# A change to a kernel

A Trainium2 kernel in Tile. Each change is traced through the code before it is run; then its result is given, and at the end why.

## The inputs

From the reference program:

~~~python
D_MODEL = 2048
BATCH = 1
SEQ = 512
DEPTH = 2
GRID_W = 64
CTX_LEN = 256
D_MIX = D_MODEL
D_CONV = D_MIX // 4
D_ATTN = D_MIX // 2
D_POOL = D_MIX // 4
N_HEADS = 8
V_DIM = D_ATTN // N_HEADS
QK_DIM = V_DIM // 2
ATTN_SCALE = QK_DIM ** -0.5
Q_BLOCK = 128
CONV_W = 3
POOL_WINDOWS = (2, 4, 8, 16)
N_POOL_GROUPS = 4
POOL_GROUP = D_POOL // N_POOL_GROUPS
ROPE_THETA = 10000.0
LN_EPS = 1e-5
RMS_EPS = 1e-5
DEEPNORM_ALPHA = (2 * DEPTH) ** 0.25
DEEPNORM_BETA = (8 * DEPTH) ** -0.25
SPLIT_SIZES = (D_CONV, D_CONV, D_CONV, D_CONV, D_ATTN, D_ATTN, D_ATTN, D_ATTN, D_POOL, D_POOL)
SPLIT_POINTS = tuple(int(s) for s in np.cumsum(SPLIT_SIZES)[:-1])
D_IN = sum(SPLIT_SIZES)
ATT_K_OFF = 4 * D_CONV + D_ATTN
ATT_V_END = 4 * D_CONV + 3 * D_ATTN
DEPTH_2 = 1
D_MIX_2 = D_MODEL
HEAD_DIM = 64
D_ATTN_2 = D_MIX_2 // 2
D_CONV_2 = D_MIX_2 - D_ATTN_2
N_Q_HEADS = D_ATTN_2 // HEAD_DIM
N_KV_HEADS = 4
GQA_GROUP = N_Q_HEADS // N_KV_HEADS
D_KV = N_KV_HEADS * HEAD_DIM
def setup_inputs(seed=0):
    out = dict(first_inputs(seed))
    for name, value in second_inputs(seed + 1).items():
        if name != "x":
            out[name + "_2"] = value
    return out
def setup_inputs(seed=0):
    import zlib
    import numpy as np
    out = dict(_drawn_inputs(seed))
    spreads = {}
    factors = {'ctx': 4.619,
     'b_mod': 6.473,
     'lam_q1': 8.0,
     'lam_k1': 8.0,
     'lam_q2': 8.0,
     'lam_k2': 8.0,
     'subln_g': 52.34,
     'pool_scale': 58.128,
     'sinks_2': 21.111,
     'rel_bias_2': 3.016}
    for name, (base, spread) in spreads.items():
        noise = np.random.default_rng([zlib.crc32(name.encode()), seed]).standard_normal(out[name].shape)
        drawn = base * np.exp(spread * noise) if base else spread * noise
        out[name] = __import__('jax').numpy.asarray(drawn.astype(out[name].dtype))
    for name, factor in factors.items():
        out[name] = (out[name] * factor).astype(out[name].dtype)
    return out
~~~

## The kernel

This version passes the check below. Parts that the changes do not touch are left out, as marked.

~~~python
import itertools
import math
from contextlib import ExitStack
import numpy as np
import concourse.bass as bass
import concourse.tile as tile
from concourse import mybir
from concourse._compat import with_exitstack
from concourse.masks import make_identity
F32 = mybir.dt.float32
F32R = mybir.dt.float32r
BF16 = mybir.dt.bfloat16
AF = mybir.ActivationFunctionType
ALU = mybir.AluOpType
AX = mybir.AxisListType
PSUM = bass.MemoryType.PSUM
DRAM = bass.MemoryType.DRAM
KT = 16
NL = 512
NCX = 256
NT = NL + NCX
D = 2048
LN_EPS = 1e-5
ALPHA_1 = 4.0 ** 0.25
ALPHA_2 = 2.0 ** 0.25
KORDER = (4, 5, 6, 7, 8, 9, 10, 11, 0, 1, 12, 13, 2, 14, 15, 3)
SWAP16 = [(j + 16) % 32 for j in range(32)]
PK = {}
_o = 0
for _n, _w in (
    ("b_mod0", 48), ("b_mod1", 48), ("b_ada", 48), ("ln_g0", 16), ("ln_g1", 16), ("ln_b0", 16),
    ("ln_b1", 16), ("conv_w0", 12), ("conv_w1", 12), ("subln0", 1), ("subln1", 1), ("psc0", 4),
    ("psc1", 4), ("cw2", 248), ("cb2", 8), ("clg2", 8), ("clb2", 8), ("bpw2", 8),
# ... lines 34 to 36 left out
PACK_W = _o
PACK_1 = PK["cw2"][0]
@with_exitstack
def mixer_stack_kernel(ctx: ExitStack, tc: tile.TileContext, a: dict, out: bass.AP):
    nc = tc.nc
    const = ctx.enter_context(tc.tile_pool(name="const", bufs=1))
    wp = ctx.enter_context(tc.tile_pool(name="wp", bufs=1))
    cp = ctx.enter_context(tc.tile_pool(name="cp", bufs=1))
    pp = ctx.enter_context(tc.tile_pool(name="pp", bufs=1, space=PSUM))
    dp = ctx.enter_context(tc.tile_pool(name="dp", bufs=1, space=DRAM))
    def pool(name, side):
        return tc.tile_pool(name=name, bufs=1, side=side, reuse_waits="tile")
    def ps_m(w=512):
        return pp.tile([128, w], F32, name="ps_m", tag="m", bufs=4)
    def ps_s():
        return pp.tile([128, 2, 512], F32, name="ps_s", tag="s", bufs=1)
    def ps_t():
        return pp.tile([128, 512], F32, name="ps_t", tag="t", bufs=1)
    def ps_v():
        return pp.tile([128, 512], F32, name="ps_v", tag="v", bufs=1)
    ident = const.tile([128, 128], F32, name="ident")
    make_identity(nc, ident)
    ones_f = wp.tile([128, 128], F32, name="ones_f", tag="wraw", bufs=4)
    nc.vector.memset(ones_f, 1.0 / 1024.0)
    ones_r = const.tile([128, 128], F32R, name="ones_r")
    nc.vector.tensor_copy(ones_r, ones_f)
    eps_t = const.tile([128, 1], F32, name="eps_t")
    nc.vector.memset(eps_t, LN_EPS)
    nhalf = const.tile([128, 1], F32, name="nhalf")
    nc.vector.memset(nhalf, -0.5)
    mone = const.tile([128, 1], F32, name="mone")
    nc.vector.memset(mone, -1.0)
    pk = const.tile([128, PACK_1], F32, name="pk")
    late = {}
    def P(name):
        o, w = PK[name]
        if o >= PACK_1:
            return late["pack"][:, o - PACK_1:o - PACK_1 + w]
        return pk[:, o:o + w]
    sink = const.tile([128, 16], F32, name="sink")
    rope_c = const.tile([128, NL], F32, name="rope_c")
    rope_s = const.tile([128, NL], F32, name="rope_s")
    subg, neglam, psc = [], [], []
    def derive_constants():
        lamv = wp.tile([128, 512], F32, name="lamv", tag="wraw", bufs=4)
        nc.sync.dma_start(lamv, a["lamv"].partition_broadcast(128))
        nc.sync.dma_start(sink, a["sinks"].partition_broadcast(128))
        for l in range(2):
            lam_init = 0.8 - 0.6 * math.exp(-0.3 * l)
            s = const.tile([128, 1], F32, name=f"subg{l}")
            nc.vector.tensor_scalar(s, P(f"subln{l}"), (1.0 - lam_init) * 0.5, None, op0=ALU.mult)
            subg.append(s)
            dots = const.tile([128, 2], F32, name=f"dots{l}")
# ... lines 90 to 95 left out
            ex = const.tile([128, 2], F32, name=f"lex{l}")
            nc.scalar.activation(ex, dots, AF.Exp)
            ng = const.tile([128, 1], F32, name=f"neglam{l}")
# ... lines 99 to 101 left out
            p = const.tile([128, 4], F32, name=f"psc{l}")
# ... lines 103 to 106 left out
    Yd = [dp.tile([128, NT], F32, name=f"yd{k}") for k in range(KT)]
    Zd = [dp.tile([128, D], F32, name=f"zd{t}") for t in range(6)]
    Gd = {n: dp.tile([1, D], F32, name=f"gd_{n}") for n in ("l0", "c0", "l1", "s", "sh_l", "sh_c")}
    EARLY = ((0, 0), (0, 1), (0, 2), (1, 0))
    PUd = {e: dp.tile([128, NT], F32, name=f"pud{e[0]}{e[1]}") for e in EARLY}
    GATES = (52, 53, 54, 55, 12, 13, 14, 15)
    PGd = [dp.tile([128, NT], F32, name=f"pgd{g}") for g in range(8)]
    def sub_lo(lo, src, hi, eng):
        eng.tensor_tensor(lo, src, hi.bitcast(F32), op=ALU.subtract)
    lo_plan = {"cycle": "P", "n": 0}
    def lo_engine():
        c = lo_plan["cycle"]
        lo_plan["n"] += 1
        return nc.gpsimd if c[lo_plan["n"] % len(c)] == "P" else nc.vector
    def load_chunk(*srcs, narrow=None):
        n = 1 if narrow else 2
        hi, lo = (
            narrow.tile([128, 512], F32R, name=f"n{x}", tag=f"n{x}", bufs=2) if narrow else
            wp.tile([128, 1024], F32R, name=f"w{x}", tag=f"w{x}", bufs=3) for x in ("hi", "lo")
        )
        for i in range(n):
            sl = slice(i * 512, (i + 1) * 512)
            raw = wp.tile([128, 512], F32, name="wraw", tag="wraw", bufs=4)
# ... lines 130 to 133 left out
    def mm3(targets, whi, wlo, first, last):
        for p, (w, part) in enumerate(((whi, 0), (whi, 1), (wlo, 0))):
            for ps, mv in targets:
                nc.tensor.matmul(ps, w, mv[part], start=(first and p == 0), stop=(last and p == 2))
    def operands(*parts, c0=0):
        return lambda k: [(ps, tuple(t[k][:, i, c0:c0 + ps.shape[-1]] for i in (0, 1))) for ps, t in parts]
    side = {"steps": iter(()), "n": 0, "late": 800}
    def along(steps, n):
        side["steps"], side["n"] = steps, n
    def advance(n):
        with tc.high_priority(offset=-side["late"]):
            for _ in range(n):
                next(side["steps"], None)
    def finish():
        advance(10 ** 4)
        side["n"] = 0
    class Unit:
        pass
    def unit_steps(w, n, movs):
        ch = None
        for k in range(KT):
            c, i = divmod(k, 8)
            if i == 0:
                ch = load_chunk(w[n, c])
            hi, lo = (t[:, i * 128:(i + 1) * 128] for t in ch)
            mm3(movs(k), hi, lo, k == 0, k == KT - 1)
    def unit(w, n, H, Hc=None):
        u = Unit()
        u.lat, u.cx = ps_m(), None
        parts = [(u.lat, H)]
        if Hc is not None:
            u.cx = ps_m(NCX)
            parts.append((u.cx, Hc))
        unit_steps(w, n, operands(*parts))
        advance(side["n"])
        return u
    def side_units(n, zero=None):
        us = [Unit() for _ in range(n)]
        cs = ps_s()
        if zero is None:
            narrow = (cs[:, 0, :NCX], cs[:, 1, :NCX], ps_t()[:, :NCX], ps_v()[:, :NCX])
        else:
            narrow = [cs[:, i // 2, (i % 2) * NCX:(i % 2 + 1) * NCX] for i in range(4)] + [ps_v()[:, :NCX]]
            for b in range(2):
                nc.tensor.matmul(cs[:, b], zero[:, :128], zero, start=True, stop=False)
        for i, u in enumerate(us):
            u.lat = ps_m() if i < 4 else ps_t()
            u.cx = narrow[i]
            u.shared = zero is not None and i < 4
        us[0].close = cs if zero is not None else None
        return us
    def side_steps(w, ns, us, H, Hc, k, ch, xp=None, zero=None):
# ... lines 186 to 201 left out
        if k == KT - 1 and us[0].close is not None:
            for b in range(2):
                nc.tensor.matmul(us[0].close[:, b], zero[:, :128], zero, start=False, stop=True)
    def silu2(dst, src, tmp):
        nc.scalar.activation(tmp, src, AF.Tanh, scale=0.5)
        nc.vector.scalar_tensor_tensor(dst, tmp, 1.0, src, op0=ALU.add, op1=ALU.mult)
    mods = {}
    def load_cvec(xp, i, tag):
        c = xp.tile([128, D], F32, name=f"ca{i}", tag=tag)
        for h in range(2):
            sl = slice(h * 1024, (h + 1) * 1024)
            nc.sync.dma_start(c[:, sl], a["cc"][i, sl].partition_broadcast(128))
        return c
    def silu_cvec(xp, c):
        t = xp.tile([128, 2, 512], F32, name="cth", tag="gjunk", bufs=1)
        for h in range(4):
            sl = slice(h * 512, (h + 1) * 512)
            nc.scalar.activation(t[:, h % 2], c[:, sl], AF.Tanh, scale=0.5)
            nc.vector.scalar_tensor_tensor(c[:, sl], t[:, h % 2], 1.0, c[:, sl], op0=ALU.add, op1=ALU.mult)
    def cvecs(xp, *idx):
        cs = [load_cvec(xp, i, f"ca{n}") for n, i in enumerate(idx)]
        for c in cs:
            silu_cvec(xp, c)
        return cs
    def new_mod(name):
        mods[name] = const.tile([128, 48], F32, name=f"mod_{name}")
    def load_gemv(xp, src, bufs):
        wm = xp.tile([128, D], F32, name="wm", tag="wm", bufs=bufs)
        nc.sync.dma_start(wm, src)
        return wm
    def dot(xp, wm, ca, dst, scale=0.5, last=False, split=False):
        if last and split:
            nc.gpsimd.tensor_tensor(wm, wm, ca, op=ALU.mult)
            nc.scalar.activation(wm, wm, AF.Copy, scale=scale, accum_out=dst)
        else:
            pr = wm if last else xp.tile([128, D], BF16, name="gjunk", tag="gjunk", bufs=1)
            nc.vector.scalar_tensor_tensor(pr, wm, scale, ca, op0=ALU.mult, op1=ALU.mult, accum_out=dst)
    def gemv(xp, src, vecs, wm_bufs=2, split=False):
        wm = load_gemv(xp, src, wm_bufs)
        for i, (ca, name, bias, n) in enumerate(vecs):
            dst = mods[name][:, n:n + 1]
            dot(xp, wm, ca, dst, last=i == len(vecs) - 1, split=split)
            nc.vector.tensor_tensor(dst, dst, P(bias)[:, n:n + 1], op=ALU.add)
    def mod_row(name, c0, dst):
        tp = ps_t()
        nc.tensor.transpose(tp[:16, :128], mods[name][:, c0:c0 + 16], ident)
        row = const.tile([16, 128], F32, name="grow", tag="gpart", bufs=1)
        nc.vector.tensor_copy(row, tp[:16, :128])
        nc.sync.dma_start(Gd[dst][0].rearrange("(r c) -> r c", r=16), row)
    def fold(name, g, b):
        m = mods[name]
        G = const.tile([128, 16], F32, name=f"G_{name}")
        B = const.tile([128, 16], F32, name=f"B_{name}")
        nc.vector.tensor_scalar(G, m[:, 16:32], 1.0, None, op0=ALU.add)
        nc.vector.tensor_tensor(B, G, b, op=ALU.mult)
        nc.vector.tensor_tensor(B, B, m[:, 0:16], op=ALU.add)
        nc.vector.tensor_tensor(G, G, g, op=ALU.mult)
        return G, B
    def rope(tp, dst, ps):
        sh = tp.tile([128, NL], F32, name="rsh", tag="rsh", bufs=1)
        nc.vector.stream_shuffle(sh, ps, SWAP16)
        nc.vector.tensor_tensor(dst, ps, rope_c, op=ALU.mult)
        nc.gpsimd.tensor_tensor(sh, sh, rope_s, op=ALU.mult)
        nc.gpsimd.tensor_tensor(dst, dst, sh, op=ALU.add)
    def evict_q(ap_, u, T):
        qr = ap_.tile([128, NT], F32, name="qr", tag="qr", bufs=1)
        rope(ap_, qr[:, :NL], u.lat)
        if u.cx is not None:
            nc.scalar.copy(qr[:, NL:], u.cx)
        Q0 = ap_.tile([128, T], F32R, name="Q0", tag="Q0", bufs=2)
        Q1 = ap_.tile([128, T], F32R, name="Q1", tag="Q1", bufs=2)
        nc.scalar.copy(Q0[0:64, :T], qr[0:64, :T])
        nc.scalar.copy(Q1[64:128, :T], qr[64:128, :T])
        sub_lo(Q0[64:128, :T], qr[0:64, :T], Q0[0:64, :T], nc.vector)
        sub_lo(Q1[0:64, :T], qr[64:128, :T], Q1[64:128, :T], nc.vector)
        return Q0, Q1
    def evict_k(ap_, u):
        kr = ap_.tile([128, NT], F32, name="qr", tag="qr", bufs=1)
        rope(ap_, kr[:, NCX:], u.lat)
        nc.scalar.copy(kr[:, :NCX], u.cx)
        KH0 = ap_.tile([128, NT], F32R, name="KH0", tag="KH0", bufs=1)
        KH1 = ap_.tile([128, NT], F32R, name="KH1", tag="KH1", bufs=1)
        KL = ap_.tile([128, NT], F32R, name="KL", tag="KL", bufs=1)
        nc.scalar.copy(KH0[0:64], kr[0:64])
        nc.scalar.copy(KH1[64:128], kr[64:128])
        nc.vector.tensor_copy(KH0[64:128], kr[0:64])
        nc.vector.tensor_copy(KH1[0:64], kr[64:128])
        sub_lo(KL[0:64], kr[0:64], KH0[0:64], nc.vector)
        sub_lo(KL[64:128], kr[64:128], KH1[64:128], nc.vector)
        return KH0, KH1, KL
    def evict_v(ap_, u, vT):
        nc.scalar.copy(vT[:, NCX:], u.lat)
        nc.scalar.copy(vT[:, :NCX], u.cx)
        Vh = ap_.tile([128, 6, 128], F32R, name="Vh", tag="Vh", bufs=1)
        Vl = ap_.tile([128, 6, 128], F32R, name="Vl", tag="Vl", bufs=1)
        for r in range(2):
            tp = ps_t()
            for i in range(3):
                kt = 3 * r + i
                nc.tensor.transpose(tp[:, i * 128:(i + 1) * 128], vT[:, kt * 128:(kt + 1) * 128], ident)
            tv = tp[:, :384].rearrange("p (k d) -> p k d", k=3)
            nc.scalar.copy(Vh[:, 3 * r:3 * r + 3], tv)
            nc.vector.tensor_tensor(
                Vl[:, 3 * r:3 * r + 3], tv, Vh[:, 3 * r:3 * r + 3].bitcast(F32), op=ALU.subtract
            )
        return Vh, Vl
    def attend(ap_, l, h, Q, K, V, SG, T):
        Q0, Q1 = Q
        KH0, KH1, KL = K
        Vh, Vl = V
        for qp in range(T // 256):
            nkt = 6 if qp < 2 else 2
            nk = nkt * 128
            ncol = nk // 2 if nkt == 6 else nk
            nch = nk // ncol
            aTh = ap_.tile([128, 6, 256], F32R, name="aTh", tag="aTh", bufs=1)
            aTl = ap_.tile([128, 6, 256], F32R, name="aTl", tag="aTl", bufs=1)
            for qi in range(2):
                q0 = qp * 256 + qi * 128
                es, ds = [], []
                for m, (Qm, KHm, r0) in enumerate(((Q0, KH0, 0), (Q1, KH1, 64))):
                    ps = ps_s()
                    for c in range(nch):
                        o = ps[:, c, :ncol]
                        nc.tensor.matmul(
                            o, Qm[:, q0:q0 + 128], KHm[:, c * ncol:(c + 1) * ncol], start=True, stop=False
                        )
                        nc.tensor.matmul(
                            o, Qm[r0:r0 + 64, q0:q0 + 128], KL[r0:r0 + 64, c * ncol:(c + 1) * ncol],
                            start=False, stop=True,
                        )
                    sv = ps[:, :nch, :ncol]
                    mx = ap_.tile([128, 1], F32, name="mx", tag="mx", bufs=4)
                    nc.vector.reduce_max(mx, sv, axis=AX.XY)
                    nb = ap_.tile([128, 1], F32, name="nb", tag="nb", bufs=4)
                    nc.vector.tensor_scalar(nb, mx, -0.125, None, op0=ALU.mult)
                    e = ap_.tile([128, NT], F32, name=f"E{m}", tag=f"E{m}", bufs=2 - m)
                    d = ap_.tile([128, 1], F32, name="dn", tag="dn", bufs=4)
                    nc.scalar.activation(
                        e[:, :nk].rearrange("p (c n) -> p c n", c=nch), sv, AF.Exp, bias=nb, scale=0.125,
                        accum_out=d,
                    )
                    r = ap_.tile([128, 1], F32, name="rd", tag="rd", bufs=4)
                    nc.vector.reciprocal(r, d)
                    es.append(e)
                    ds.append(r)
                nc.vector.tensor_tensor(ds[1], ds[1], neglam[l], op=ALU.mult)
                E0, E1 = (e[:, :nk] for e in es)
                nc.vector.tensor_scalar(E1, E1, ds[1], None, op0=ALU.mult)
                nc.vector.scalar_tensor_tensor(E0, E0, ds[0], E1, op0=ALU.mult, op1=ALU.add)
                for r in range((nkt + 2) // 3):
                    n = min(3, nkt - 3 * r)
                    tp = ps_t()
                    for i in range(n):
                        kt = 3 * r + i
                        nc.tensor.transpose(tp[:, i * 128:(i + 1) * 128], E0[:, kt * 128:(kt + 1) * 128], ident)
                    tv = tp[:, :n * 128].rearrange("p (k d) -> p k d", k=n)
                    dh = aTh[:, 3 * r:3 * r + n, qi * 128:(qi + 1) * 128]
                    dl = aTl[:, 3 * r:3 * r + n, qi * 128:(qi + 1) * 128]
                    nc.scalar.copy(dh, tv)
                    nc.vector.tensor_tensor(dl, tv, dh.bitcast(F32), op=ALU.subtract)
            ov = ps_v()
            o = ov[:, :256]
            for kt in range(nkt):
                for p, (v, t) in enumerate(((Vh, aTh), (Vh, aTl), (Vl, aTh))):
                    nc.tensor.matmul(
                        o, v[:, kt], t[:, kt], start=(kt == 0 and p == 0), stop=(kt == nkt - 1 and p == 2)
                    )
            y = SG[:, qp * 256:(qp + 1) * 256]
            nc.vector.scalar_tensor_tensor(y, o, subg[l], y, op0=ALU.mult, op1=ALU.mult)
            o2 = ap_.tile([128, 256], F32, name="o2", tag="o2", bufs=1)
            nc.scalar.square(o2, o)
            o2h = ap_.tile([128, 256], F32R, name="o2h", tag="o2h", bufs=1)
            o2l = ap_.tile([128, 256], F32R, name="o2l", tag="o2l", bufs=1)
            nc.vector.tensor_copy(o2h, o2)
            sub_lo(o2l, o2, o2h, nc.vector)
            msv = ps_v()
            ms = msv[:, :256]
            nc.tensor.matmul(ms, ones_r, o2h, start=True, stop=False)
            nc.tensor.matmul(ms, ones_r, o2l, start=False, stop=True)
            if qp == 0:
                rt = ap_.tile([128, 512], F32, name="rt", tag="rt", bufs=1)
                nc.scalar.copy(rt[:, :256], ms)
                continue
            r = slice(256, 512) if qp == 1 else slice(0, 256)
            nc.scalar.copy(rt[:, r], ms)
            n = 512 if qp == 1 else 256
            nc.scalar.activation(rt[:, :n], rt[:, :n], AF.Sqrt, bias=eps_t, scale=8.0)
            for i in range(n // 256):
                q0 = (0, 256)[i] if qp == 1 else 512
                ri = rt[:, i * 256:(i + 1) * 256]
                y = SG[:, q0:q0 + 256]
                nc.vector.reciprocal(ri, ri)
                nc.vector.tensor_tensor(y, y, ri, op=ALU.mult)
            o = 0 if qp == 1 else 512
            nc.sync.dma_start(Yd[4 + h][:, o:o + n], SG[:, o:o + n])
    def attention(ap_, l, w, H, Hc, started=None):
        cx = Hc if l == 0 else None
        T = NT if l == 0 else NL
        for h in range(8):
            if h == 0 and started:
                uq, uk, uv, ug = started
            else:
                uq = unit(w, 16 + h, H, cx)
            Q = evict_q(ap_, uq, T)
            if not (h == 0 and started):
                uk = unit(w, 24 + h, H, Hc)
            K = evict_k(ap_, uk)
            if not (h == 0 and started):
                uv = unit(w, 32 + h, H, Hc)
            vT = ap_.tile([128, NT], F32, name="vT", tag="qr", bufs=1)
            V = evict_v(ap_, uv, vT)
            if not (h == 0 and started):
                ug = unit(w, 40 + h, H, cx)
            SG = ap_.tile([128, T], F32, name="SG", tag="SG", bufs=1)
            for ps, o, n in ((ug.lat, 0, NL), (ug.cx, NL, NCX)):
                if ps is not None:
                    th = ap_.tile([128, NL], F32, name="rsh", tag="rsh", bufs=1)
                    silu2(SG[:, o:o + n], ps, th[:, :n])
            attend(ap_, l, h, Q, K, V, SG, T)
        for e in EARLY:
            if e[0] == l:
                u = unit(w, 48 + e[1], H, cx)
                t = ap_.tile([128, NT], F32, name="pu", tag="qr", bufs=1)
                nc.scalar.copy(t[:, :NL], u.lat)
                if l == 0:
                    nc.scalar.copy(t[:, NL:], u.cx)
                nc.sync.dma_start(PUd[e][:, :T], t[:, :T])
    def early_gate(xp, g):
        t = xp.tile([128, NT], F32, name="pgr", tag="pgr", bufs=1)
        nc.sync.dma_start(t, PGd[g])
        for v, (o, n) in enumerate(((0, NL), (NL, NCX))):
            nc.vector.tensor_scalar(t[:, o:o + n], t[:, o:o + n], pgb[:, v, g:g + 1], None, op0=ALU.add)
        return t
    def conv_tile(xp, l, w, j, H, cx, T):
        seqs = ((0, 0, NL), (NL, NL + 2, NCX))[:1 if cx is None else 2]
        pt = lambda u, o: u.lat if o == 0 else u.cx
        cw = P(f"conv_w{l}")
        u = unit(w, j, H, cx)
        uu = xp.tile([128, T], F32, name="uu", tag="uu", bufs=1)
        for o, vo, n in seqs:
            nc.scalar.copy(uu[:, o:o + n], pt(u, o))
        V = xp.tile([128, T + 4], F32, name="V", tag="V", bufs=1)
        u = unit(w, 8 + j, H, cx)
        yc = xp.tile([128, T], F32, name="yc", tag="yc", bufs=1)
        for o, vo, n in seqs:
            nc.vector.memset(V[:, vo:vo + 1], 0.0)
            nc.vector.memset(V[:, vo + n + 1:vo + n + 2], 0.0)
            nc.vector.tensor_tensor(V[:, vo + 1:vo + 1 + n], pt(u, o), uu[:, o:o + n], op=ALU.mult)
            y = yc[:, o:o + n]
            nc.vector.tensor_scalar(y, V[:, vo:vo + n], cw[:, j:j + 1], None, op0=ALU.mult)
            for i in (1, 2):
                nc.vector.scalar_tensor_tensor(
                    y, V[:, vo + i:vo + i + n], cw[:, 4 * i + j:4 * i + j + 1], y, op0=ALU.mult, op1=ALU.add
                )
        u = unit(w, 4 + j, H, cx)
        for o, vo, n in seqs:
            nc.vector.tensor_tensor(yc[:, o:o + n], pt(u, o), yc[:, o:o + n], op=ALU.mult)
        gate = early_gate(xp, 4 + j) if l == 0 else unit(w, 12 + j, H, cx)
        for o, vo, n in seqs:
            th = xp.tile([128, NL], F32, name="th", tag="th", bufs=2)
# ... lines 463 to 467 left out
    def pool_tile(xp, l, w, g, H, cx, T):
# ... lines 469 to 471 left out
        W = T + 16 * len(seqs)
        U = xp.tile([128, T + 32], F32, name="U", tag="V", bufs=1)
# ... lines 474 to 481 left out
        rc = xp.tile([128, T], F32, name="rc", tag="dl", bufs=1)
        nc.sync.dma_start(rc, a["rcount"][g, :T].partition_broadcast(128))
        s, step, wd = U, 1, W
        while step < win:
            wd -= step
            s2 = xp.tile([128, T + 32], F32, name="S2", tag="pgr" if step in (1, 4) else "dh", bufs=1)
            nc.gpsimd.tensor_tensor(s2[:, :wd], s[:, :wd], s[:, step:step + wd], op=ALU.add)
            s, step = s2, step * 2
        dd = xp.tile([128, T], F32, name="dd", tag="yc", bufs=1)
# ... lines 491 to 494 left out
        dh = xp.tile([128, T], F32R, name="dh", tag="dh", bufs=1)
        dl = xp.tile([128, T], F32R, name="dl", tag="dl", bufs=1)
        nc.scalar.copy(dh[:, :T], dd[:, :T])
        sub_lo(dl[:, :T], dd[:, :T], dh[:, :T], nc.gpsimd)
        pw = xp.tile([128, 128], F32, name="pw", tag="pw", bufs=1)
        nc.sync.dma_start(pw, a["pool_w"][l, g])
        ph = xp.tile([128, 128], F32R, name="ph", tag="ph", bufs=1)
        pl = xp.tile([128, 128], F32R, name="pl", tag="pl", bufs=1)
# ... lines 503 to 505 left out
        y = xp.tile([128, T], F32, name="yp", tag="yc", bufs=1)
        for o, vo, n in seqs:
            th = xp.tile([128, NL], F32, name="th", tag="th", bufs=2)
# ... lines 509 to 515 left out
    def y_tiles(pool_, name, n, tag, ks=KT):
        ts = [pool_.tile([128, 2, n], F32R, name=f"{name}{k}", tag=f"{tag}{k}") for k in reversed(range(ks))]
        return ts[::-1]
    def load_y(yp, t, o, n, k):
        raw = yp.tile([128, n], F32, name=f"yraw{n}", tag=f"yraw{n}", bufs=2)
        nc.sync.dma_start(raw, Yd[k][:, o:o + n])
        nc.scalar.copy(t[:, 0], raw)
        sub_lo(t[:, 1], raw, t[:, 0], nc.gpsimd if k % 2 else nc.vector)
        return t[:, 0], t[:, 1]
    def w_out_group(rp, w, Y, toks, res, gate, alpha, bufs=4, raw=False):
        n = len(toks)
        rs = [rp.tile([128, D], F32, name="r", tag="r", bufs=bufs) for _ in toks]
        st = [rp.tile([128, 4, 6], F32, name="bst", tag="bst", bufs=6) for _ in toks]
        for cc in range(4):
# ... lines 530 to 534 left out
            gt = rp.tile([128, 512], F32, name="gt", tag="gt", bufs=1)
# ... lines 536 to 554 left out
        for i in range(n):
            mv = rp.tile([128, 2], F32, name="mv", tag="mv", bufs=6)
            nc.vector.bn_aggr(mv, st[i])
            rstd = rp.tile([128, 1], F32, name="rstd", tag="rstd", bufs=6)
            nc.vector.tensor_scalar(rstd, mv[:, 1:2], LN_EPS, None, op0=ALU.add)
            nc.gpsimd.tensor_tensor(rstd, rstd, nhalf, op=ALU.pow)
            if raw:
                nm = rp.tile([128, 1], F32, name="nm", tag="nm", bufs=6)
# ... lines 563 to 568 left out
    def make_h(rp, rs, H, G, B, c0=0):
        n = len(rs)
        for k in range(KT):
# ... lines 572 to 574 left out
            hf = rp.tile([128, 512], F32, name="hf", tag="hf", bufs=2)
# ... lines 576 to 581 left out
    def res_dram(rp, src):
        def f(row, cc):
            t = rp.tile([128, 512], F32, name="xr", tag="xr", bufs=3)
            nc.sync.dma_start(t, src[row * 128:(row + 1) * 128, cc * 512:(cc + 1) * 512])
            return t
        return f
    def res_norm(rp, l):
        cache = {}
        def f(row, cc):
            sl = slice(cc * 512, (cc + 1) * 512)
            if cc not in cache:
                ts = []
                for nm in ("ln_g", "ln_b"):
                    t = rp.tile([128, 512], F32, name=f"x{nm}", tag=f"x{nm}", bufs=1)
# ... lines 596 to 599 left out
            t = rp.tile([128, 512], F32, name="xr", tag="xr", bufs=3)
# ... lines 601 to 605 left out
    L, R = "left", "right"
    es_h = ExitStack()
    hp = es_h.enter_context(pool("h0", L))
    H = [hp.tile([128, 2, NL], F32R, name=f"h0_{k}") for k in range(KT)]
    Hc = [cp.tile([128, 2, NCX], F32R, name=f"hc0_{k}", tag=f"c{k}") for k in range(KT)]
# ... lines 611 to 614 left out
    pgb = const.tile([128, 2, 8], F32, name="pgb")
    w0 = a["w_in"][0]
    halves = (("l0", 0, NL, H), ("c0", NL, NCX, Hc))
    with pool("start", R) as sp:
# ... lines 619 to 623 left out
        def split_h(k, hf, i, eng):
            nm, o, n, dst = halves[i]
            nc.scalar.copy(dst[k][:, 0], hf[:, o:o + n])
            sub_lo(dst[k][:, 1], hf[:, o:o + n], dst[k][:, 0], eng)
        zf = sp.tile([128, 512], F32, name="zf")
        nc.vector.memset(zf, 0.0)
        zero = sp.tile([128, 512], F32R, name="zero")
        nc.vector.tensor_copy(zero, zf)
        for p, (g0, n) in enumerate(((0, 5), (5, 3))):
            z = zero if n > 4 else None
            ns, us, ch = GATES[g0:g0 + n], side_units(n, z), []
            for k in range(KT):
                if p == 0:
                    wm = wms.pop() if wms else load_gemv(sp, a["w_mod"][0][16 + k], 3)
                    xr = sp.tile([128, NT], F32, name="xT", tag="xT", bufs=2)
                    nc.sync.dma_start(xr[:, :NL], a["xT"][k])
                    nc.sync.dma_start(xr[:, NL:], a["ctxT"][k])
                    hf = sp.tile([128, NT], F32, name="hf0", tag="hf0", bufs=2)
                    s1 = [sp.tile([128, 1], F32, name=f"s1{i}", tag=f"s1{i}", bufs=3) for i in range(2)]
                    def scale(i):
                        if k == 0 and i == 1:
                            silu_cvec(sp, cc_)
                        dot(sp, wm, (cl, cc_)[i], s1[i], last=i == 1, split=k % 2 == 1)
                        b = P("b_mod0")[:, 16 + k:17 + k]
                        nc.vector.tensor_scalar(s1[i], s1[i], b, 1.0, op0=ALU.add, op1=ALU.add)
                    def rows(i):
                        nm, o, n, dst = halves[i]
                        nc.scalar.activation(hf[:, o:o + n], xr[:, o:o + n], AF.Copy, scale=s1[i])
                        split_h(k, hf, i, nc.vector)
# ... lines 653 to 658 left out
            for g, u in enumerate(us):
                pg = sp.tile([128, NT], F32, name="pg", tag="xT", bufs=2)
                nc.scalar.copy(pg[:, :NL], u.lat)
                nc.vector.tensor_copy(pg[:, NL:], u.cx)
                nc.sync.dma_start(PGd[g0 + g], pg)
        ns, us, ch = (16, 24, 32, 40), side_units(4), []
        for k in range(KT):
            hf = sp.tile([128, NT], F32, name="hf0", tag="hf0", bufs=2)
            for i, (nm, o, n, dst) in enumerate(halves):
                nc.vector.scalar_tensor_tensor(
                    hf[:, o:o + n], dst[k][:, 0].bitcast(F32), mods[nm][:, k:k + 1], dst[k][:, 1].bitcast(F32),
                    op0=ALU.add, op1=ALU.add,
                )
                split_h(k, hf, i, nc.gpsimd if k % 2 == 0 else nc.vector)
            side_steps(w0, ns, us, H, Hc, k, ch)
        derive_constants()
        mod_row("l0", 0, "sh_l")
        mod_row("c0", 0, "sh_c")
    def dots(xp, vecs, scale, srcs, dst, bufs, pool_every=0):
        n = len(srcs)
        for q in range(4):
            sl = slice(q * 512, (q + 1) * 512)
            vs = []
            for v, src in enumerate(vecs):
                t = xp.tile([128, 512], F32, name=f"gv{v}", tag=f"gv{v}", bufs=1)
                if isinstance(src, str):
                    nc.sync.dma_start(t, Gd[src][0, sl].partition_broadcast(128))
                else:
                    nc.sync.dma_start(t, a["cc"][src, sl].partition_broadcast(128))
                    th = xp.tile([128, 512], F32, name="gw", tag="gw", bufs=bufs)
                    nc.scalar.activation(th, t, AF.Tanh, scale=0.5)
                    nc.vector.scalar_tensor_tensor(t, th, 1.0, t, op0=ALU.add, op1=ALU.mult)
                vs.append(t)
            part = dst
            if q:
                t = const.tile([128, 2, 32], F32, name="gpart", tag="gpart", bufs=1)
                part = [t[:, v] for v in range(len(vs))]
            for i, src in enumerate(srcs):
                w = xp.tile([128, 512], F32, name="gw", tag="gw", bufs=bufs)
                nc.sync.dma_start(w, src[:, sl])
                for v, t in enumerate(vs):
                    if pool_every and (i * len(vs) + v) % pool_every == 0:
                        pr = xp.tile([128, 512], F32, name="gpr", tag="gj", bufs=1)
                        nc.gpsimd.tensor_tensor(pr, w, t, op=ALU.mult)
                        nc.scalar.activation(pr, pr, AF.Copy, scale=scale, accum_out=part[v][:, i:i + 1])
                        continue
                    junk = xp.tile([128, 512], F32, name="gpr", tag="gj", bufs=1)
                    nc.vector.scalar_tensor_tensor(
                        junk, w, scale, t, op0=ALU.mult, op1=ALU.mult, accum_out=part[v][:, i:i + 1]
                    )
                yield
            if q:
                for d, p in zip(dst, part):
                    nc.vector.tensor_tensor(d[:, :n], d[:, :n], p[:, :n], op=ALU.add)
    def mod_dots(xp, names, vecs, w, bias, n0, n1, bufs=2, pool_every=0):
        dst = [mods[nm][:, n0:n1] for nm in names]
        yield from dots(xp, vecs, 0.5, [w[i] for i in range(n0, n1)], dst, bufs, pool_every)
        for d in dst:
            nc.vector.tensor_tensor(d, d, P(bias)[:, n0:n1], op=ALU.add)
    def mod_dots1(xp, l, n0, n1, bufs=2, pool_every=0):
        return mod_dots(xp, (f"l{l}", f"c{l}"), (0, 1), a["w_mod"][l], f"b_mod{l}", n0, n1, bufs, pool_every)
    def mod_dots2(xp, n0, n1, bufs=2, pool_every=0):
        return mod_dots(xp, ("s",), (2,), a["w_ada"][0], "b_ada", n0, n1, bufs, pool_every)
    with pool("attn0", R) as ap_:
        along(itertools.chain(
            dots(ap_, ("sh_l", "sh_c"), 1.0, [a["w_gateT"][g] for g in range(8)], [pgb[:, 0], pgb[:, 1]], 2, 1),
            mod_dots1(ap_, 0, 32, 48, 2, 1),
        ), 3)
        attention(ap_, 0, w0, H, Hc, started=us)
        finish()
    steps = [(kind, int(j)) for kind, j in (x.split() for x in
             ("conv 0", "pool 0", "conv 1", "pool 1", "conv 2", "pool 2", "pool 3", "conv 3"))]
    es_y = ExitStack()
    raw_pool = []
    def branch(xp, l, H, cx, T, steps):
        for kind, j in steps:
            (conv_tile if kind == "conv" else pool_tile)(xp, l, a["w_in"][l], j, H, cx, T)
    def early_y(l, n):
        yp = es_y.enter_context(pool(f"y{l}a", (R, L)[l]))
        raw_pool.append(yp)
        return [load_y(yp, yp.tile([128, 2, NL], F32R, name=f"y{l}_{k}"), 0, NL, k) for k in KORDER[:n]]
    def late_y(l, Y):
        yp = es_y.enter_context(pool(f"y{l}b", (R, L)[l]))
        ks = KORDER[len(Y):]
        ts = [yp.tile([128, 2, NL], F32R, name=f"y{l}_{k}") for k in reversed(ks)]
        return Y + [load_y(raw_pool[-1], t, 0, NL, k) for k, t in zip(ks, reversed(ts))]
    xp = es_h.enter_context(pool("conv0", L))
    branch(xp, 0, H, Hc, NT, steps[:1])
    mod_row("l0", 32, "l0")
    mod_row("c0", 32, "c0")
    Y = early_y(0, 6)
    with pool("dots1", R) as gp:
        along(mod_dots1(gp, 1, 0, 20, 4), 10)
        branch(xp, 0, H, Hc, NT, steps[1:])
        finish()
    es_h.close()
    Y = late_y(0, Y)
    lo_plan["cycle"] = "PD"
    es_r = ExitStack()
    rp = es_r.enter_context(pool("r0", L))
    new_mod("s")
    along(mod_dots1(rp, 1, 20, 32, 4), 2)
    rs = w_out_group(rp, a["w_out"][0], Y, [(t, t) for t in range(4)], res_dram(rp, a["x"]), "l0", ALPHA_1)
    finish()
    F_l1 = fold("l1", P("ln_g0"), P("ln_b0"))
    F_c1 = fold("c1", P("ln_g0"), P("ln_b0"))
    es_y.close()
    es_h = ExitStack()
    hp = es_h.enter_context(pool("h1", R))
    H = [hp.tile([128, 2, NL], F32R, name=f"h1_{k}") for k in range(KT)]
    make_h(rp, rs, H, *F_l1)
    for t in range(4):
        nc.sync.dma_start(Zd[t], rs[t])
    Yc = [load_y(rp, t, NL, NCX, k) for k, t in zip(KORDER, y_tiles(cp, "yc0_", NCX, "c"))]
    along(mod_dots2(rp, 0, 8, 4), 1)
    rs = w_out_group(rp, a["w_out"][0], Yc, [(0, 0), (1, 1)], res_dram(rp, a["ctx"]), "c0", ALPHA_1)
    finish()
    Hc = [cp.tile([128, 2, NCX], F32R, name=f"hc1_{k}", tag=f"c{k}") for k in range(KT)]
    make_h(rp, rs, Hc, *F_c1)
    es_r.close()
    lo_plan["cycle"] = "P"
    with pool("attn1", L) as ap_:
        along(mod_dots2(ap_, 8, 40, 2, 1), 4)
        attention(ap_, 1, a["w_in"][1], H, Hc)
        finish()
    xp = es_h.enter_context(pool("conv1", R))
    branch(xp, 1, H, None, NL, steps[:1])
    with pool("gemv1", L) as gp:
        cl, cs = cvecs(gp, 0, 2)
        todo = [(a["w_mod"][1][n], [(cl, "l1", "b_mod1", n)]) for n in range(32, 48)]
        todo += [(a["w_ada"][0][n], [(cs, "s", "b_ada", n)]) for n in range(40, 48)]
        for i in range(4):
            for src, vecs in todo[6 * i:6 * i + 6]:
                gemv(gp, src, vecs)
            branch(xp, 1, H, None, NL, steps[i + 1:i + 2])
        mod_row("l1", 32, "l1")
        mod_row("s", 32, "s")
        F_s = fold("s", P("ln_g1"), P("ln_b1"))
    es_y = ExitStack()
    Y = early_y(1, 10)
    branch(xp, 1, H, None, NL, steps[5:])
    es_h.close()
    Y = late_y(1, Y)
    lo_plan["cycle"] = "PD"
    es_r = ExitStack()
    rp = es_r.enter_context(pool("r1", R))
    Ha = [cp.tile([128, 2, 256], F32R, name=f"h2a_{k}", tag=f"c{k}") for k in range(KT)]
    rs = w_out_group(rp, a["w_out"][1], Y, [(0, 0), (1, 1)], res_norm(rp, 0), "l1", ALPHA_1)
    make_h(rp, rs, Ha, *F_s)
    for t in range(2):
        nc.sync.dma_start(Zd[t], rs[t])
    rs = w_out_group(rp, a["w_out"][1], Y, [(2, 2), (3, 3)], res_norm(rp, 0), "l1", ALPHA_1)
    es_y.close()
    es_h = ExitStack()
    hp = es_h.enter_context(pool("h2", L))
    H = [hp.tile([128, 2, NL], F32R, name=f"h2_{k}") for k in range(KT)]
    make_h(rp, rs, H, *F_s, c0=256)
    for t in range(2):
        nc.sync.dma_start(Zd[2 + t], rs[t])
    w2 = a["w_in_2"]
    first = (28, 20, 29, 21)
    begun = {n: ps_m() for n in first}
    for n in first:
        unit_steps(w2, n, operands((begun[n][:, :256], Ha)))
    for n in first:
        unit_steps(w2, n, operands((begun[n][:, 256:], H), c0=256))
    for k in range(KT):
        nc.scalar.copy(H[k][:, :, :256], Ha[k].bitcast(F32))
    es_r.close()
    def proj(n):
        return begun[n] if n in begun else unit(w2, n, H).lat
    lo_plan["cycle"] = "P"
    acc = [cp.tile([128, NL], F32, name=f"acc{j}", tag=f"c{j}") for j in range(8)]
    es_s = ExitStack()
    sgp = es_s.enter_context(pool("sgc", R))
    late["pack"] = sgp.tile([128, PACK_W - PACK_1], F32, name="pack2")
    nc.sync.dma_start(late["pack"], a["pack"][:, PACK_1:])
    cw2 = P("cw2")
    nc.vector.tensor_scalar(cw2, cw2, 0.5, None, op0=ALU.mult)
    SGC = []
    def gate_tile(j):
        ps = proj(36 + j)
        t = (rope_c, rope_s)[j] if j < 2 else (sgp if j < 4 else yp).tile([128, NL], F32, name=f"sgc{j}")
        silu2(t, ps, t)
        SGC.append(t)
    with pool("attn2", R) as ap_:
        def ct(name, bufs=1, dt=F32, w=NL):
            return ap_.tile([128, w], dt, name=name, tag=name, bufs=bufs)
        def glu_tile(j):
            ps = proj(28 + j)
            th = ct("gth")
            nc.scalar.activation(th, ps, AF.Tanh, scale=0.5)
            ps = proj(20 + j)
            U = ct("gu", 2)
            nc.vector.scalar_tensor_tensor(U, th, 1.0, ps, op0=ALU.add, op1=ALU.mult)
            A = acc[j]
            wj = lambda i: cw2[:, i * 8 + j:i * 8 + j + 1]
            nc.vector.tensor_scalar(A, U, wj(30), P("cb2")[:, j:j + 1], op0=ALU.mult, op1=ALU.add)
            for i in range(29, -1, -1):
                s = 30 - i
                nc.vector.scalar_tensor_tensor(
                    A[:, s:], U[:, :NL - s], wj(i), A[:, s:], op0=ALU.mult, op1=ALU.add
                )
        glu_tile(0)
        glu_tile(1)
        KH = [cp.tile([128, NL], F32R, name=f"kh2_{g}", tag=f"c{8 + g}") for g in range(4)]
        KL = [cp.tile([128, NL], F32R, name=f"kl2_{g}", tag=f"c{12 + g}") for g in range(4)]
        VH = [ap_.tile([128, 4, 128], F32R, name=f"vh2_{g}") for g in range(4)]
        VL = [ap_.tile([128, 4, 128], F32R, name=f"vl2_{g}") for g in range(4)]
        for j in range(2):
            ps = proj(8 + j)
            kf = ct("kf")
            nc.scalar.copy(kf, ps)
            for s in range(2):
                g, r = 2 * j + s, 64 * s
                src = kf[r:r + 64]
                nc.scalar.copy(KH[g][0:64], src)
                nc.scalar.copy(KH[g][64:128], src)
                sub_lo(KL[g][0:64], src, KH[g][r:r + 64], nc.vector)
                sub_lo(KL[g][64:128], src, KH[g][r:r + 64], nc.vector)
        for j in range(2):
            ps = proj(10 + j)
            kf = ct("kf")
            nc.scalar.copy(kf, ps)
            tp = ps_t()
            for t in range(4):
                nc.tensor.transpose(tp[:, t * 128:(t + 1) * 128], kf[:, t * 128:(t + 1) * 128], ident)
            tv = tp.rearrange("p (t d) -> p t d", t=4)
            for s in range(2):
                g = 2 * j + s
                src = tv[:, :, 64 * s:64 * s + 64]
                for e in range(2):
                    dst = slice(64 * e, 64 * e + 64)
                    nc.scalar.copy(VH[g][:, :, dst], src)
                    nc.vector.tensor_tensor(VL[g][:, :, dst], src, VH[g][:, :, dst].bitcast(F32), op=ALU.subtract)
        mask = ap_.tile([128, 256], F32, name="mask")
        nc.sync.dma_start(mask, a["mask"])
        def band_tile(j):
            g = j // 2
            ps = proj(j)
            qf = ct("kf")
            nc.scalar.copy(qf, ps)
            QE, QO = ct("QE", 2, F32R), ct("QO", 2, F32R)
            nc.scalar.copy(QE[0:64], qf[0:64])
            nc.scalar.copy(QO[64:128], qf[64:128])
            sub_lo(QE[64:128], qf[0:64], QE[0:64], nc.vector)
            sub_lo(QO[0:64], qf[64:128], QO[64:128], nc.vector)
            ps = proj(12 + j)
            SG, th = ct("SG2", 2), ct("gth")
            silu2(SG, ps, th)
            bt = ap_.tile([128, 2, 256], F32, name="bt", tag="bt", bufs=2)
            nc.sync.dma_start(bt, a["bias"][j])
            nc.gpsimd.tensor_tensor(bt, bt, mask[:, None, :].to_broadcast([128, 2, 256]), op=ALU.add)
            sk = sink[:, 2 * j:2 * j + 2]
            y = ct("y2", 2)
            for b in range(4):
# ... lines 915 to 927 left out
                E = ap_.tile([128, 2, 256], F32, name="E2", tag="E2", bufs=2)
# ... lines 929 to 931 left out
                sm = ap_.tile([128, 8], F32, name="sm", tag="sm", bufs=4)
# ... lines 933 to 968 left out
            nc.sync.dma_start(Yd[j][:, :NL], y)
        def channel_mean(src):
            ps = ps_m()
            for j in range(8):
                x = src(j)
                sh, sl_ = ct("sh", 1, F32R), ct("sl", 1, F32R)
                nc.scalar.copy(sh, x)
                sub_lo(sl_, x, sh, nc.vector)
                nc.tensor.matmul(ps, ones_r, sh, start=(j == 0), stop=False)
                nc.tensor.matmul(ps, ones_r, sl_, start=False, stop=(j == 7))
            return ps
        def squared(j):
            sq = ct("gu", 2)
            nc.scalar.square(sq, acc[j])
            return sq
        def norm_mean():
            mean = channel_mean(lambda j: acc[j])
            for j in range(8):
                nc.vector.tensor_tensor(acc[j], acc[j], mean, op=ALU.subtract)
        def norm_scale():
            var = channel_mean(squared)
            rt = ct("rt")
            nc.scalar.activation(rt, var, AF.Sqrt, bias=eps_t)
            nc.vector.reciprocal(rt, rt)
            for j in range(8):
                A, th = acc[j], ct("gth")
                nc.vector.tensor_tensor(A, A, rt, op=ALU.mult)
                nc.vector.tensor_scalar(
                    A, A, P("clg2")[:, j:j + 1], P("clb2")[:, j:j + 1], op0=ALU.mult, op1=ALU.add
                )
                silu2(A, A, th)
# ... lines 1000 to 1009 left out
    with pool("y2", R) as yp:
        Y = [load_y(yp, t, 0, NL, k) for k, t in enumerate(y_tiles(yp, "y2_", NL, "y", 8))]
# ... lines 1012 to 1016 left out
        VC = []
        for j in range(8):
            vh = cp.tile([128, NL], F32R, name=f"vch{j}", tag=f"c{8 + j}")
            vl = vp.tile([128, NL], F32R, name=f"vcl{j}")
# ... lines 1021 to 1023 left out
        for j in range(8):
# ... lines 1025 to 1029 left out
            pw = yp.tile([128, NL], F32, name="pw2", tag="yraw512", bufs=2)
            nc.vector.tensor_scalar(pw, ps, 0.5, P("bpw2")[:, j:j + 1], op0=ALU.mult, op1=ALU.add)
            nc.vector.scalar_tensor_tensor(pw, pw, 0.5, SGC[j], op0=ALU.mult, op1=ALU.mult)
            if j < 4:
                yh, yl = (cp.tile([128, NL], F32R, name=f"yc2{j}{i}", tag=f"c{2 * j + i}") for i in (0, 1))
            else:
                yh, yl = (yp.tile([128, NL], F32R, name=f"yc2{j}{i}") for i in (0, 1))
# ... lines 1037 to 1043 left out
        for nm in ("ln_g_2", "ln_b_2"):
            t = rp.tile([128, D], F32, name=nm)
# ... lines 1046 to 1066 left out
def _layout(v):
    f = np.float32
    feat = lambda t: np.ascontiguousarray(t.reshape(-1, 128).T)
    def w_units(w, nk):
        return np.ascontiguousarray(
            w.reshape(nk // 8, 8, 128, -1, 128).transpose(3, 0, 2, 1, 4)
        ).reshape(-1, nk // 8, 128, 1024)
    def w_rows(w, order=range(16)):
        w = w.reshape(16, 128, 2048)[list(order)]
        return np.ascontiguousarray(w.reshape(8, 2, 128, 4, 512).transpose(3, 0, 2, 1, 4)).reshape(4, 8, 128, 1024)
# ... lines 1077 to 1082 left out
    a["w_mod"] = np.ascontiguousarray(v["w_mod"].transpose(0, 2, 1)).reshape(2, 48, 128, 2048)
    a["w_ada"] = np.ascontiguousarray(v["w_ada_2"].transpose(0, 2, 1)).reshape(1, 48, 128, 2048)
    a["w_in"] = np.stack([w_units(v["w_in"][l], 16) for l in range(2)])
    a["w_gateT"] = np.ascontiguousarray(
# ... lines 1087 to 1097 left out
    parts = {
        "b_mod0": feat(v["b_mod"][0]), "b_mod1": feat(v["b_mod"][1]), "b_ada": feat(v["b_ada_2"][0]),
        "cw2": feat(v["conv_w_2"][0]), "cb2": feat(v["conv_b_2"][0]), "clg2": feat(v["conv_ln_g_2"][0]),
        "clb2": feat(v["conv_ln_b_2"][0]), "bpw2": feat(v["b_pw_2"][0]),
# ... lines 1102 to 1134 left out
def kernel(**inputs):
# ... lines 1136 to 1139 left out
    for name, arr in _layout({k: np.asarray(x) for k, x in inputs.items()}).items():
        arr = np.ascontiguousarray(arr)
        arrays[f"in_{name}_dram"] = arr
        aps[name] = nc.dram_tensor(
            f"in_{name}_dram", arr.shape, mybir.dt.from_np(arr.dtype), kind="ExternalInput"
        ).ap()
    out = nc.dram_tensor("out_0_dram", (512, 2048), F32, kind="ExternalOutput").ap()
# ... lines 1147 to 1151 left out
~~~

## The check

Each version is built for the chip and then run in the instruction-level simulator with its race detector on. The run must end, and the outputs must be finite and agree with the reference within bounds. A version can fail by a data race, a semaphore race, a deadlock, NaN or inf, wrong values, a read of memory that it has not written, or a refusal by the build. The simulator fills memory that was never written with NaN and refuses most reads of bytes that still belong to an earlier tile. Tile gives a tile its slot at its first write; tiles of one tag take their slots in the order in which the code first writes them, while other ready work may be reordered; a deadlock over slots is found when the kernel is built.

## Change 1, to the kernel above

~~~diff
--- before.py
+++ after.py
@@ -335,7 +335,7 @@
                     nc.vector.reduce_max(mx, sv, axis=AX.XY)
                     nb = ap_.tile([128, 1], F32, name="nb", tag="nb", bufs=4)
                     nc.vector.tensor_scalar(nb, mx, -0.125, None, op0=ALU.mult)
-                    e = ap_.tile([128, NT], F32, name=f"E{m}", tag=f"E{m}", bufs=2 - m)
+                    e = ap_.tile([128, NT], F32, name=f"E{m}", tag=f"E{m}", bufs=2 - m if l == 0 else 1)
                     d = ap_.tile([128, 1], F32, name="dn", tag="dn", bufs=4)
                     nc.scalar.activation(
                         e[:, :nk].rearrange("p (c n) -> p c n", c=nch), sv, AF.Exp, bias=nb, scale=0.125,
@@ -778,7 +778,6 @@
     es_r.close()
     lo_plan["cycle"] = "P"
     with pool("attn1", L) as ap_:
-        along(mod_dots2(ap_, 8, 40, 2, 1), 4)
         attention(ap_, 1, a["w_in"][1], H, Hc)
         finish()
     xp = es_h.enter_context(pool("conv1", R))
@@ -786,9 +785,9 @@
     with pool("gemv1", L) as gp:
         cl, cs = cvecs(gp, 0, 2)
         todo = [(a["w_mod"][1][n], [(cl, "l1", "b_mod1", n)]) for n in range(32, 48)]
-        todo += [(a["w_ada"][0][n], [(cs, "s", "b_ada", n)]) for n in range(40, 48)]
+        todo += [(a["w_ada"][0][n], [(cs, "s", "b_ada", n)]) for n in range(8, 48)]
         for i in range(4):
-            for src, vecs in todo[6 * i:6 * i + 6]:
+            for src, vecs in todo[14 * i:14 * i + 14]:
                 gemv(gp, src, vecs)
             branch(xp, 1, H, None, NL, steps[i + 1:i + 2])
         mod_row("l1", 32, "l1")
~~~

### Trace

1. The hunks, in order.
 - Hunk 1, `attend`: the buffer count of tag `E0`/`E1` becomes `2 - m if l == 0 else 1`. The shape stays [128, 768] F32.
 - Hunk 2, pool `attn1`: `along(mod_dots2(ap_, 8, 40, 2, 1), 4)` goes. With it go tags `gv0`, `gw` and `gj` in that pool, its own use of const tag `gpart`, and the writes of `mods["s"][:, 8:40]`.
 - Hunk 3, pool `gemv1`: the `w_ada` range grows from 40..47 to 8..47, and the slices change from 6 to 14 per trip. It touches `wm` (2 slots), `mods["s"]` and `b_ada`.

2. How does the new expression parse? Python reads it as `(2 - m) if l == 0 else 1`. Layer 0 gives E0 2 slots and E1 1; layer 1 gives 1 and 1. `attn0` and `attn1` are separate pools, and `attention` passes its own `l`, so one tag never carries two counts within a pool.

3. Can a single E0 slot close a cycle? Take layer 1, head 0, qp 0.
 - qi=0: Exp writes E0, Exp writes E1, the vector ops scale E1 and combine into E0, and six transposes read E0 through `ps_t`.
 - qi=1: the next Exp into E0 must wait for those six transposes. They need E0, `ident` and the `t` bank, whose previous contents are read by `nc.scalar.copy(dh, tv)` and the subtract, all written earlier in the code.
 - On ScalarE those copies precede the qi=1 Exp in code, and nothing in qi=0 needs a qi=1 result. PSUM tag `s` (1 slot) for qi=1 is released by its own reduce and Exp, and the only thing that Exp additionally waits for is older.
 - Middle trip (head 4, qp 1) and last (head 7, qp 1, qi 1) have the same edges. E1 already turns over one slot in this manner, and every wait points backwards, so there is no cycle. The cost is overlap only.

4. Does anything hold an old E0 past its slot? `es` is rebuilt for each qi, and the last use is the transpose loop inside that qi. After it, only `aTh` and `aTl` are read. No stale read arises.

5. What does `advance` do in attention 1 without the `along`? The preceding `finish()` after `along(mod_dots2(rp, 0, 8, 4), 1)` exhausts that generator and sets `side["n"] = 0`. Then `range(0)` runs nothing in each `unit`. The retained `finish()` calls `next(side["steps"], None)` on an exhausted generator, which returns None. No instruction using the closed `rp` can be emitted.

6. Are all 48 columns of `mods["s"]` written before being read? `mod_dots2(rp, 0, 8, 4)` covers 0..7. The list now has 16 + 40 = 56 entries, and 4 trips of 14 cover them: trip 0 has `l1` 32..45; trip 1 has `l1` 46, 47 and `s` 8..19; trip 2 has `s` 20..33; trip 3 has `s` 34..47. The readers are `mod_row("s", 32, "s")` (32:48) and `fold("s", ...)` (0:32), both after the loop. `mod_row("l1", 32, "l1")` also follows it. No printed line between `attn1` and the loop reads `s`.

7. Is each value the same quantity? The removed path computed 0.5·Σ w·(tanh(c/2)+1)·c from `cc[2]`, plus `b_ada`. `cvecs(gp, 0, 2)` builds `cs` from `cc[2]` by the same formula, and `gemv` calls `dot` with scale 0.5, then adds `P("b_ada")[:, n:n + 1]`. `w_ada` is shaped (1, 48, 128, 2048), so `[0][n]` is [128, 2048], matching `wm`. The sum is F32 over 2048 terms in one piece instead of four, so only rounding differs. The bias is in the early pack, since `b_ada` precedes `cw2`.

8. Operands and slots of `gemv`: one vector means `last=True` and `split=False`, so VectorE runs in place with `wm` as output and `dst` as accumulator. Both SBUF tensor inputs start at partition 0, so the different-quadrant hang condition on the Trainium skill's VectorE page is not met. With 2 `wm` slots, load 2 waits for dot 0, load 28 for dot 26, and load 55 for dot 53. The bias add after each accumulator is a same-engine read-after-write, which that page says the DRAIN does not protect; it is a tile dependency on `mods["s"]` for which Tile emits the wait.

9. Space: `gemv1` keeps its tags and counts, and `attn1` only shrinks. Pool nesting and sides are unchanged, and `conv1` still opens after `attn1` closes.

10. Left-out parts of `conv_tile`, `pool_tile` and `make_h` are not guessed at. The printed signatures give them no new argument, and `F_s` has the same form.

11. Weighing: no fault was met. The riskiest access is the read of `mods["s"][:, 8:40]` in `fold` and `mod_row`, closed by `todo[14 * i:14 * i + 14]` covering all 56 entries. The single E0 slot is second, closed by its backward-only waits. The forecast is a pass.

Verdict before the run: it passes the check (chance of passing: 95 in 100).

### Result

The version passed the check.

## Why change 1 passed

A near version read memory that it had not written, or went out of bounds:

~~~text
RuntimeError: Attempt to read data for sbuf tensor mod_s_12323 (id: 2104) accessed memory that's uninitialized
~~~

From that version to this one:

~~~diff
--- before.py
+++ after.py
@@ -786,7 +786,7 @@
         cl, cs = cvecs(gp, 0, 2)
         todo = [(a["w_mod"][1][n], [(cl, "l1", "b_mod1", n)]) for n in range(32, 48)]
-        todo += [(a["w_ada"][0][n], [(cs, "s", "b_ada", n)]) for n in range(40, 48)]
+        todo += [(a["w_ada"][0][n], [(cs, "s", "b_ada", n)]) for n in range(8, 48)]
         for i in range(4):
-            for src, vecs in todo[6 * i:6 * i + 6]:
+            for src, vecs in todo[14 * i:14 * i + 14]:
                 gemv(gp, src, vecs)
             branch(xp, 1, H, None, NL, steps[i + 1:i + 2])
~~~

The place most open to breakage is `mods["s"][:, 8:40]`. Change 1 deletes `along(mod_dots2(ap_, 8, 40, 2, 1), 4)`, the only writer of those 32 columns, while `mod_row("s", 32, "s")` still reads columns 32 to 47 and `fold("s", ...)` reads 0 to 31.

Two lines keep it right. `range(8, 48)` makes 40 `w_ada` entries, so `todo` holds 56, and `todo[14 * i:14 * i + 14]` over four trips runs all 56. Columns 0 to 7 come from `mod_dots2(rp, 0, 8, 4)`. Every column is therefore written before both readers. `gemv` computes the same quantity: `cc[2]`, scale 0.5, then `b_ada`.

The near version kept `range(40, 48)` and slices of 6, so columns 8 to 39 had no writer. The message names tensor `mod_s_12323` as uninitialized memory. It names no instruction; likely the reader is an operation in `fold`. The wider range with slices of 6 (not run) would take 24 entries and stop at column 15.

The deciding rule, that a version can fail by a read of memory that it has not written, is stated by the check and shown by the message; the coverage comes from the code.

On a chip. No chip run of this version is shown, and a pass in the simulator leaves that open.

The trace in hindsight. The forecast was right. Step 6 decided it: 16 + 40 = 56 entries, four trips of 14, ending at `s` column 47, before both readers. Step 7 rightly matched the formula and the bias, and step 5 rightly found the old generator exhausted. The result settles the doubt about a slot cycle from one `E0` buffer in layer 1 (step 3) and the uninitialized-read doubt. Step 10 named left-out functions without resting on them.

To carry over. When a change removes a generator that fills columns of a tile and hands them to another loop, count the new list against the loop's slice length and trip count, and check that every column a later reader takes is written.
